# A change to a kernel

A Trainium2 kernel in raw Bass. Each change is traced through the code before it is run; then its result is given, and at the end why.

## The inputs

From the reference program:

~~~python
D_MODEL = 1024
BATCH = 1
SEQ = 256
DEPTH = 1
DEC_BATCH = 8
DEC_SEQ = 1
PAST_LEN = 2048
PAGE_SIZE = 128
D_CONV = D_MODEL
CONV_W = 3
D_SSM = D_MODEL
SSM_H = 16
SSM_GROUPS = D_SSM // SSM_H
STATE_N = 64
DT_MIN = 0.001
DT_MAX = 0.1
N_EXPERTS = 64
TOP_K = 8
N_ROUTE_GROUPS = 8
TOPK_GROUPS = 4
D_EXPERT = 256
D_SHARED = 256
ROUTED_SCALE = 2.5
LN_EPS = 1e-5
ALPHA = (2.0 * DEPTH) ** 0.25
BETA = (8.0 * DEPTH) ** -0.25
D_IN = 3 * D_CONV + D_SSM + 2 * D_MODEL
kernel_name = "hybrid_shortconv_s5_moe_decode_step"
F32 = jnp.float32
~~~

The reference program's inputs, by name, type and shape:

~~~text
x_prompt: float32 [1, 256, 1024]
x_sample: float32 [8, 1, 1024]
state_conv: float32 [1, 8, 2, 1024]
state_ssm_re: float32 [1, 8, 64, 64]
state_ssm_im: float32 [1, 8, 64, 64]
w_in: float32 [1, 1024, 6144]
b_in: float32 [1, 6144]
conv_w: float32 [1, 3, 1024]
w_conv_out: float32 [1, 1024, 1024]
a_re: float32 [1, 64, 64]
a_im: float32 [1, 64, 64]
log_dt: float32 [1, 64]
ssm_b_re: float32 [1, 64, 64, 16]
ssm_b_im: float32 [1, 64, 64, 16]
ssm_c_re: float32 [1, 64, 16, 64]
ssm_c_im: float32 [1, 64, 16, 64]
ssm_d: float32 [1, 1024]
w_glu: float32 [1, 1024, 1024]
b_glu: float32 [1, 1024]
w_ssm_out: float32 [1, 1024, 1024]
w_o: float32 [1, 1024, 1024]
ln1_g: float32 [1, 1024]
ln1_b: float32 [1, 1024]
w_router: float32 [1, 1024, 64]
router_bias: float32 [1, 64]
w_gate: float32 [1, 64, 1024, 256]
w_up: float32 [1, 64, 1024, 256]
w_down: float32 [1, 64, 256, 1024]
ws_gate: float32 [1, 1024, 256]
ws_up: float32 [1, 1024, 256]
ws_down: float32 [1, 256, 1024]
ln2_g: float32 [1, 1024]
ln2_b: float32 [1, 1024]
~~~

## The kernel

This version passes the check below. Parts that the changes do not touch are left out, as marked.

~~~python
from contextlib import ExitStack
import numpy as np
import concourse.bass as bass
from concourse import mybir
ALU = mybir.AluOpType
ACT = mybir.ActivationFunctionType
AX = mybir.AxisListType
F32 = mybir.dt.float32
I32 = mybir.dt.int32
BF16 = mybir.dt.bfloat16
P = 128
D = 1024
KC = D // P
LP = 256
NS = 8
T = LP + NS
G, H, N = 64, 16, 64
NT = G * N // P
PB = P // 32
SEG = 64
NSEG = LP // SEG
SS = NS // NSEG
ROW = SEG + SS
HC = KC // 2
E = 64
F = 256
FC = F // P
TOPK, RG, TOPG = 8, 8, 4
EG = E // RG
ROUTED_SCALE = 2.5
EPS = 1e-5
ALPHA = 2.0 ** 0.25
TC = 3
US, CG, XC, BG, GA, GB, CONV, GLU, SSM, OUT = (i * KC for i in range(10))
STRIPS = 10 * KC
RING = 4
UNIT = 2
UNITS = NT // UNIT
TURN_AT = 6
X_FROM = CG + 4
Y_AFTER = [35, 36, 38, 39, 41, 42, 44, 45]
X_PARTS = 4
V_BIN = 0
V_BGLU = V_BIN + 6 * KC
V_CW = V_BGLU + KC
V_D = V_CW + 3 * KC
V_LN = V_D + KC
V_ARE = V_LN + 4 * KC
V_AIM = V_ARE + NT
V_LDT = V_AIM + NT
V_RB = V_LDT + NT
NV = V_RB + E
EXP_C = [1.0 / 5040, 1.0 / 720, 1.0 / 120, 1.0 / 24, 1.0 / 6, 0.5, 1.0, 1.0]
LN2_HI, LN2_LO = 0.693359375, -2.12194440e-4
PI2_A, PI2_B, PI2_C = 6.28125, 1.9350051879882812e-03, 3.0199159819567e-07
MAGIC = 12582912.0
GONE = -1e30
class Steps:
    def __init__(self, eng, sem):
        self.eng, self.sem, self.n = eng, sem, 0
    def did(self, ins):
        ins.then_inc(self.sem, 1)
        self.n += 1
        return self.n
    def settle(self):
        self.eng.wait_ge(self.sem, self.n)
def build(nc, x_t, w_front, vecs, b_sm, c_sm, h0, conv_state, w_router, w_gu, w_dn,
          o_y, o_conv_p, o_conv_s, o_ssm_p, o_ssm_s):
    with ExitStack() as ctx:
        def sb(name, shape, dt=F32):
            return ctx.enter_context(nc.sbuf_tensor(name, shape, dt))
        def sem(name):
            return ctx.enter_context(nc.semaphore(name))
        def carve(flat, *shapes):
            at, out = 0, []
            for shape in shapes:
                n = int(np.prod(shape))
                names = "abcd"[:len(shape)]
                v = flat[:, at:at + n].rearrange(f"p ({' '.join(names)}) -> p {' '.join(names)}", **{m: k for m, k in zip(names, shape)})
                out.append(v)
                at += n
            assert at <= flat.shape[1], (at, flat.shape)
            return out
        SL = 64
        SLOTS = 4
        PAIRS = E // 2
        BIG = float(1 << 20)
        GU_BANK = 0
        SUM_BANKS = (1, 7, 4, 5)
        SUMS = len(SUM_BANKS)
        MEAN_BANK, SQUARE_BANK = (4, 2), (7, 6)
        SHARED_BANKS = (7, 4, 5, 1)
        LAST_BANKS = (3, 6, 1, 7, 0, 5, 4, 3)
        vec = sb("vec", [P, NV])
        ident = sb("ident", [P, P])
        ones = sb("ones", [P, P])
        tri = sb("tri", [P, P])
        tri16 = sb("tri16", [P, P], BF16)
        ones16 = sb("ones16", [P, P], BF16)
        mu = sb("mu", [P, 3, T])
        sml = sb("sml", [P, 24, NT])
# ... lines 102 to 104 left out
        xT = sb("xT", [P, KC, T])
        us = sb("us", [P, KC, T])
        cgb = sb("cgb", [P, KC, T])
        xcb = sb("xcb", [P, KC, T])
        bgb = sb("bgb", [P, KC, T])
        ring = sb("ring", [P, RING, KC, P])
# ... lines 111 to 127 left out
        top8, cmp, before, scores_t = carve(x_rows, (TC, RG, 8), (TC, RG, RG), (RG, RG), (2 * P,))
# ... lines 129 to 132 left out
        SLOT_PAIRS = ((4, 5), (0, 1), (2, 3))
        DOWN_PAIRS = ((4, 5), (0, 1), (2, 3), (7, 5), (0, 1), (2, 3))
# ... lines 135 to 139 left out
        S, = carve(s_flat.bitcast(BF16), (2, TC, 2 * SL))
        sw, = carve(sw_flat.bitcast(BF16), (2, T))
        pk, = carve(pk_flat.bitcast(BF16), (TC, E))
        wr_g = y_flat[:, D:D + KC * E].rearrange("p (k e) -> p k e", k=KC)
        HT = T - P
        logits_t = y_flat[:, D + KC * E:D + KC * E + HT]
        sw_last, channel_sum, sw_sums = carve(xT[:].rearrange("p k t -> p (k t)"), (T,), (T,), (2, T))
        meta, dest, gain, row_sum = carve(sml[:].rearrange("p a t -> p (a t)"), (2, 2), (2, 1), (2, 1), (2, 1))
        r_, x1, sq = xcb[:], cgb[:], us[:]
        acc = x1
        tok = [P, P, NS]
        x_dram = nc.dram_tensor("x_rows_dram", [T, D], F32, kind="Internal").ap()
        tokid = small[:, 0:TC]
        router_bias = sml[:, 23, 0:1]
        psum = ctx.enter_context(nc.psum_tensor("banks", [P, 8, 512], F32))
        Y_BANK = (4, 5)
        X_BANKS = (psum[:, 0:2], psum[:, 2:4], psum[:, 4:6])
        scores_in = psum[:].rearrange("p b f -> p (b f)")[:, 6 * 512 - E:6 * 512 - E + TC * E].rearrange("p (c e) -> p c e", c=TC)
        s_vec, s_b, s_c, s_h0, s_cst = (sem(n) for n in ("vec_loaded", "b_loaded", "c_loaded", "h0_loaded", "cst_loaded"))
        slot_loaded = [sem(f"slot{i}_loaded") for i in range(RING)]
        x_in = [sem(f"x_part{i}_loaded") for i in range(X_PARTS)]
        second_strip = [sem(f"second_strip_half{h}_loaded") for h in range(2)]
        strips_done = sem("strips_done")
        bank_free = [sem(f"bank{i}_free") for i in range(2)]
# ... lines 164 to 192 left out
        m_ready = sem("m_ready")
        conv_stored = sem("conv_stored")
        ssm_stored = sem("ssm_stored")
        centered = sem("centered")
        squared = sem("squared")
        stat_out = sem("stat_out")
        var_ready = sem("var_ready")
        std_ready = sem("std_ready")
        x1_ready = sem("x1_ready")
        logits_ready = sem("logits_ready")
        scores_ready = sem("scores_ready")
        gained = sem("router_gained")
        bias_out = sem("router_bias_out")
# ... lines 206 to 210 left out
        router_loaded = sem("router_loaded")
# ... lines 212 to 260 left out
        def over_segments(table, k):
            return table[:, UNIT * k:UNIT * k + UNIT].rearrange("p (o t) s -> p o t s", o=1).broadcast_to([P, NSEG, UNIT, SEG])
        def by_segments(ap):
            return ap.rearrange("p t (g s) -> p g t s", s=SEG)
        def half_prod(k, i):
            return (prod, prod_odd)[k // 2 % 2][:, k % 2, i].rearrange("p (g t s) -> p g t s", t=UNIT, s=SEG)
        def with_sine(c, u, r):
            return prod[:, c % 2, 2 * u + r].rearrange("p (g t s) -> p g t s", t=UNIT, s=SEG)
        def prompt_part(r, k):
            return xt[:, r, :, UNIT * k:UNIT * k + UNIT, 0:SEG]
        def samples(ap):
            return ap.rearrange("p t (g i) -> p g t i", i=SS)
        with nc.Block() as block:
            PER_TURN = 6
            TURNS = (PAIRS - 2) // PER_TURN
            MORE = (6, 5, 5, 6)
            MOST = TURNS + sum(MORE)
            assert 2 + PER_TURN * TURNS == PAIRS and len(MORE) == T // SL
            def n_turns(eng):
                eng.wait_ge(lists_ready, 1)
                return eng.value_load(rounds[0:1, 0:1], min_val=TURNS, max_val=MOST)
            HALVES = [slice(D // 2 * h, D // 2 * (h + 1)) for h in range(2)]
            @block.sync
            def _(sp):
                for i in range(X_PARTS):
                    part = slice(KC // X_PARTS * i, KC // X_PARTS * (i + 1))
                    sp.dma_start(xT[:, part], x_t[:, part]).then_inc(x_in[i], 16)
                    sp.dma_start(ring[:, 0, part], w_front[0, :, P * part.start:P * part.stop]).then_inc(x_in[i], 16)
                    if i == 0:
                        sp.dma_start(vec[:], vecs).then_inc(s_vec, 16)
                for h in range(2):
                    sp.dma_start(ring[:, 1, HC * h:HC * h + HC], w_front[1, :, P * HC * h:P * HC * (h + 1)]).then_inc(second_strip[h], 16)
                sp.dma_start(ring[:, 2], w_front[2]).then_inc(slot_loaded[2], 16)
                sp.dma_start(b_in_sm, b_sm).then_inc(s_b, 16)
                sp.dma_start(ring[:, 3], w_front[3]).then_inc(slot_loaded[3], 16)
                sp.dma_start(h0s, h0).then_inc(s_h0, 16)
                sp.dma_start(cst[:], conv_state).then_inc(s_cst, 16)
                sp.dma_start(cS, c_sm).then_inc(s_c, 16)
                def load_gu(s, w, halves=range(2)):
                    for h in halves:
                        sp.dma_start(gu[s][:, HC * h:HC * h + HC], w[:, HC * 2 * F * h:HC * 2 * F * (h + 1)]).then_inc(gu_in[s][h], 16)
                parts = [("gu", 2, 0), ("dn", 2, 0), ("gu", 3, 1), ("dn", 3, 1), ("gu", 0, 4), ("dn", 4, 2), ("gu", 4, 2), ("dn", 5, 3), ("gu", E, 3), ("dn", E, 6)]
                for n in range(RING, STRIPS):
                    sp.wait_ge(strips_done, n - RING + 1)
                    sp.dma_start(ring[:, n % RING], w_front[n]).then_inc(slot_loaded[n % RING], 16)
                    if n == CONV + RING:
                        sp.wait_ge(u_ready, 1)
                        sp.dma_start(o_conv_p, cgb[:, :, LP - 2:LP]).then_inc(conv_stored, 16)
                        sp.dma_start(o_conv_s[:, :, 0], cst[:, :, 1]).then_inc(conv_stored, 16)
                        sp.dma_start(o_conv_s[:, :, 1], cgb[:, :, LP:T]).then_inc(conv_stored, 16)
                    if n == GLU + 2:
                        sp.wait_ge(fin_ready, 4)
                        sp.dma_start(o_ssm_p, sml[:, 18:20]).then_inc(ssm_stored, 16)
                        sp.dma_start(o_ssm_s, h0s).then_inc(ssm_stored, 16)
                        sp.wait_ge(y_ready_ssm, KC)
                        sp.dma_start(wr, w_router).then_inc(router_loaded, 16)
                    if n > GLU + 2 and n % 2 == 0 and parts:
                        kind, e, s = parts.pop(0)
                        if s == 4:
                            sp.wait_ge(ssm_stored, 16 * 2)
                        if kind == "gu":
                            load_gu(s, w_gu[e])
                        else:
                            sp.dma_start(dn[s], w_dn[e]).then_inc(dn_in[s], 16)
                sp.wait_ge(strips_done, STRIPS)
                load_gu(5, w_gu[1])
                sp.dma_start(dn[4], w_dn[0]).then_inc(dn_in[4], 16)
                sp.wait_ge(stat_out, 2)
                sp.dma_start(dn[5], w_dn[1]).then_inc(dn_in[5], 16)
                sp.wait_ge(x1_scaled, KC)
                sp.dma_start(dn[7], w_dn[6]).then_inc(dn_in[7], 16)
                for c in range(TC):
# ... lines 333 to 339 left out
                def refill(it, slots, downs, experts):
                    for h, through in enumerate((gu_mid, gu_done)):
                        sp.wait_ge(through, it + 1)
                        for s, e in zip(slots, experts):
                            sp.dma_start(gu[s][:, HC * h:HC * h + HC], w_gu[bass.ds(e, 1), :, HC * 2 * F * h:HC * 2 * F * (h + 1)].rearrange("o p f -> (o p) f")).then_inc(gu_in[s][h], 16)
                    sp.wait_ge(dn_done, it + 1)
                    for s, e in zip(downs, experts):
                        if s is not None:
                            sp.dma_start(dn[s], w_dn[bass.ds(e, 1)].rearrange("o p f -> (o p) f")).then_inc(dn_in[s], 16)
# ... lines 349 to 362 left out
            def _(pool):
                st = Steps(pool, pool_own)
                st.did(pool.memset(ones[:], 1.0))
                st.did(pool.memset(ones16[:], 1.0))
                st.settle()
                pool.affine_select(out=ident[:], in_=ones[:], pattern=[[-1, P]], compare_op=ALU.is_equal,
                                   fill=0.0, base=0, channel_multiplier=1).then_inc(ident_ready, 1)
                pool.affine_select(out=tri[:], in_=ones[:], pattern=[[1, P]], compare_op=ALU.is_gt,
                                   fill=0.0, base=0, channel_multiplier=-1).then_inc(before_ready, 1)
                pool.wait_ge(s_c, 16)
                pool.tensor_scalar(cS[:, 1], cS[:, 1], -1.0, None, ALU.mult).then_inc(negc_ready, 1)
                for k in range(UNITS):
                    pool.wait_ge(demod_done, k + 1)
                    pool.tensor_tensor(prompt_part(0, k), half_prod(k, 0), half_prod(k, 1), ALU.add)
                    pool.tensor_tensor(prompt_part(1, k), half_prod(k, 2), half_prod(k, 3), ALU.subtract).then_inc(xt_made, 1)
                pool.wait_ge(bx_ready, 2 * UNITS)
                pool.tensor_scalar(c_re_neg, cS[:, 0], -1.0, None, ALU.mult).then_inc(negc_ready, 1)
                pool.wait_ge(scanned, 1)
                for r in range(2):
                    pool.tensor_copy(samples(h0s[:, r]), xt[:, r, :, :, SEG:ROW]).then_inc(fin_ready, 1)
                pool.wait_ge(router_loaded, 16)
                pool.wait_ge(y_ready_ssm, KC)
                for k in range(KC):
                    pool.tensor_scalar(wr_g[:, k], wr[:, k], vec[:, V_LN + k:V_LN + k + 1], None, ALU.mult).then_inc(gained, 1)
                pool.wait_ge(strips_done, STRIPS)
                pool.affine_select(out=before, in_=ones[:, 0:RG * RG].rearrange("p (g h) -> p g h", g=RG), pattern=[[1, RG], [-1, RG]],
                                   compare_op=ALU.is_gt, fill=0.0, base=0, channel_multiplier=0).then_inc(before_ready, 1)
                for b in range(2):
                    pool.wait_ge(bank_free[b], STRIPS // 2)
                for u in range(2):
                    pool.iota(iota[:, u].rearrange("p (a c b) -> p a c b", a=2, c=8), pattern=[[32, 2], [1 - 2 * u, 8], [8, 4]], base=7 * u,
                              channel_multiplier=0, allow_small_or_imprecise_dtypes=True).then_inc(iotas_ready, 1)
                pool.iota(tokid, pattern=[[P, TC]], base=1, channel_multiplier=1, allow_small_or_imprecise_dtypes=True).then_inc(iotas_ready, 1)
                pool.iota(token_no, pattern=[[1, T]], base=1, channel_multiplier=0, allow_small_or_imprecise_dtypes=True).then_inc(numbers_ready, 1)
                pool.wait_ge(rows_stored, 16 * TC)
                pool.wait_ge(gathers_cleared, 1)
                last_x = pool.to_reg(T - 1)
                def gather(u):
                    pool.sem_inc(rows_moved, 1)
                    pool.indirect_dma_start(x_rows, None, x_dram, bass.IndirectOffsetOnAxis(ap=idx[:, u:u + 1], axis=0),
                                            bounds_check=last_x, oob_is_err=False).then_inc(gathered[u], 16)
                for u in range(2):
                    pool.wait_ge(idx_ready, u + 1)
                    if u:
                        pool.wait_ge(turned, 1)
                    gather(u)
                turns = n_turns(pool)
                def gather_next(it, u):
                    pool.wait_ge(idx_ready, it + 3)
                    pool.wait_ge(turned, it + 2)
                    gather(u)
                with pool.Fori(0, turns) as q:
                    for k in range(PER_TURN):
                        gather_next(q * PER_TURN + k, k % 2)
            @block.scalar
            def _(act):
                act.wait_ge(before_ready, 1)
                act.activation(tri16[:], tri[:], ACT.Copy).then_inc(tri_ready, 1)
                act.wait_ge(angles_ready, 1)
                act.activation(sml[:, 8:10], sml[:, 8:10], ACT.Sin).then_inc(sines_ready, 1)
                act.wait_ge(s_vec, 16)
                def projected(n, out, func):
                    act.wait_ge(strips_done, n + 1)
                    act.activation(out[:, n % KC], psum[:, 6 + n % 2, 0:T], func,
                                   bias=vec[:, V_BIN + n:V_BIN + n + 1]).then_inc(bank_free[n % 2], 1)
                for n in range(US, TURN_AT):
                    projected(n, us, ACT.Identity)
# ... lines 430 to 446 left out
                act.activation(us[:], us[:], ACT.Gelu_apprx_tanh).then_inc(z_ready, 1)
                for n in range(GLU, SSM):
                    act.wait_ge(strips_done, n + 1)
                    act.activation(xcb[:, n % KC], psum[:, 6 + n % 2, 0:T], ACT.Sigmoid,
                                   bias=vec[:, V_BGLU + n % KC:V_BGLU + n % KC + 1]).then_inc(bank_free[n % 2], 1)
                def squares(nth, src):
                    for n in range(KC):
                        act.wait_ge(centered, nth * KC + n + 1)
                        act.activation(sq[:, n], src[:, n], ACT.Square).then_inc(squared, 1)
                    act.wait_ge(var_ready, nth + 1)
                    act.activation(mu[:, 1], mu[:, 0], ACT.Abs_reciprocal_sqrt).then_inc(std_ready, 1)
                squares(0, r_)
                act.activation(sml[0:1, 22, 0:1], ones[0:1, 0:1], ACT.Sigmoid)
                act.wait_ge(bias_out, 1)
                act.activation(router_bias, psum[:, 1, 0:1], ACT.Copy).then_inc(bias_ready, 1)
                act.wait_ge(scores_cleared, 1)
                act.wait_ge(bias_ready, 1)
                act.wait_ge(logits_scaled, 2)
                act.activation(scores_t[:, 0:HT], logits_t, ACT.Sigmoid, bias=router_bias).then_inc(scores_ready, 1)
                for n in range(KC):
                    act.wait_ge(x1_scaled, n + 1)
                    act.activation(x1[:, n], x1[:, n], ACT.Identity, bias=vec[:, V_LN + KC + n:V_LN + KC + n + 1]).then_inc(x1_ready, 1)
                for c in range(TC):
                    act.wait_ge(xrow_turned, c + 1)
                    act.activation(xrow[c][0:tok[c]], psum[0:tok[c], 2 * (c % 2):2 * (c % 2) + 2].rearrange("p b f -> p (b f)"), ACT.Copy).then_inc(xrow_ready, 1)
                act.wait_ge(picks_ready, 1)
                act.activation(x_rows.rearrange("p (k m) -> p k m", m=P), ones[:].rearrange("p (o m) -> p o m", o=1).broadcast_to([P, KC, P]),
                               ACT.Copy, scale=0.0).then_inc(gathers_cleared, 1)
                turns = n_turns(act)
                def rows_in(it):
                    act.wait_ge(turned, it)
                    act.activation(xg.rearrange("p (b k) s -> p b (k s)", b=2), psum[:, 2:4], ACT.Copy).then_inc(xg_ready, 1)
# ... lines 479 to 484 left out
                for n in range(KC):
                    act.activation(acc[:, n], x1[:, n], ACT.Copy, scale=ALPHA).then_inc(acc_ready, 1)
                def visit(it, u, first=False, last=False):
                    act.wait_ge(gu_done, it + 1)
                    if first:
# ... lines 490 to 497 left out
                    if last:
                        act.wait_ge(gain_ready, it + 1)
                        for h, half in enumerate(HALVES):
                            act.wait_ge(last_dn, h + 1)
                            act.activation(y_rest[:, half], psum[:, 4 + h, :], ACT.Copy, scale=gain[:, u]).then_inc(last_rows, 1)
                        return
                    act.wait_ge(dn_done, it + 1)
                    act.wait_ge(gain_ready, it + 1)
                    act.activation(y_terms[:, 0], psum[:, 4:6].rearrange("p b f -> p (b f)"), ACT.Copy, scale=gain[:, u]).then_inc(first_term, 1)
                    act.wait_ge(rest_ready, it + 1)
                    act.activation(y_terms[:, 1], y_rest, ACT.Copy).then_inc(second_term, 1)
# ... lines 509 to 514 left out
                for n in range(KC):
                    act.wait_ge(y_scaled, n + 1)
                    act.activation(x1[:, n], x1[:, n], ACT.Identity, bias=vec[:, V_LN + 3 * KC + n:V_LN + 3 * KC + n + 1]).then_inc(y_ready, 1)
            @block.vector
            def _(dve):
                st = Steps(dve, dve_own)
                def do(ins):
                    st.did(ins)
                    st.settle()
                V = vec
                a_re, a_im, ldt = (V[:, c:c + NT] for c in (V_ARE, V_AIM, V_LDT))
                S_ = [sml[:, i] for i in range(24)]
                dt_, ard, aid, mag, lr, li, fr, fi = S_[0:8]
                sin_, cos_, t0, t1, t2, t3 = S_[8:14]
                def exp(out, x):
                    do(dve.tensor_scalar(t0, x, 1.4426950408889634, MAGIC, ALU.mult, ALU.add))
                    do(dve.tensor_scalar(t0, t0, -MAGIC, None, ALU.add))
                    do(dve.tensor_scalar(t0, t0, -126.0, 127.0, ALU.max, ALU.min))
                    do(dve.scalar_tensor_tensor(t1, t0, -LN2_HI, x, ALU.mult, ALU.add))
                    do(dve.scalar_tensor_tensor(t1, t0, -LN2_LO, t1, ALU.mult, ALU.add))
                    do(dve.tensor_scalar(t2, t1, EXP_C[0], None, ALU.mult))
                    for c in EXP_C[1:-1]:
                        do(dve.scalar_tensor_tensor(t2, t2, c, t1, ALU.add, ALU.mult))
                    do(dve.tensor_scalar(t3.bitcast(I32), t0, 127.0, 8388608.0, ALU.add, ALU.mult))
                    do(dve.scalar_tensor_tensor(out, t2, EXP_C[-1], t3, ALU.add, ALU.mult))
# ... lines 540 to 570 left out
                def wide(v, m):
                    return v.rearrange("p (t o) -> p t o", o=1).broadcast_to([P, NT, m])
# ... lines 573 to 666 left out
                def turned_forward(k):
                    ct, sn = over_segments(cosT, k), over_segments(sinT, k)
                    g_re, g_im = prompt_part(0, k), prompt_part(1, k)
                    c = UNIT * k // PB
                    u = k % (PB // UNIT)
                    st.did(dve.tensor_tensor(with_sine(c, u, 0), g_im, sn, ALU.mult))
                    do(dve.tensor_tensor(with_sine(c, u, 1), g_re, sn, ALU.mult))
                    dve.tensor_tensor(g_re, g_re, ct, ALU.mult)
                    dve.tensor_tensor(g_im, g_im, ct, ALU.mult).then_inc(rot_done, 1)
                def skip_added(c):
                    dve.wait_ge(y_ready_ssm, c + 1)
                    y = psum[:, Y_BANK[c % 2], 0:T].rearrange("p (g s) -> p g s", s=ROW)
                    u_p = us[:, c, 0:LP].rearrange("p (g s) -> p g s", s=SEG)
                    u_s = us[:, c, LP:T].rearrange("p (g i) -> p g i", i=SS)
                    skip = V[:, V_D + c:V_D + c + 1]
                    dve.scalar_tensor_tensor(u_p, u_p, skip, y[:, :, 0:SEG], ALU.mult, ALU.add)
                    dve.scalar_tensor_tensor(u_s, u_s, skip, y[:, :, SEG:ROW], ALU.mult, ALU.add).then_inc(y_used, 1)
                def convolution():
                    for b in range(2):
                        dve.wait_ge(bank_free[b], BG // 2)
                    dve.wait_ge(s_cst, 16)
                    do(dve.tensor_tensor(cgb[:], cgb[:], xcb[:], ALU.mult))
                    dve.sem_inc(u_ready, 1)
                    def cw(k, n):
                        return V[:, V_CW + k * KC + n:V_CW + k * KC + n + 1]
# ... lines 692 to 702 left out
                    for b in range(2):
                        dve.wait_ge(bank_free[b], GA // 2)
                    do(dve.tensor_tensor(xcb[:], xcb[:], bgb[:], ALU.mult))
                    dve.sem_inc(v_ready, 1)
# ... lines 707 to 713 left out
                    skip_added(c_)
                for b in range(2):
                    dve.wait_ge(bank_free[b], CONV // 2)
                for n in range(CONV, GLU):
                    dve.wait_ge(strips_done, n + 1)
                    dve.tensor_tensor(bgb[:, n % KC], psum[:, 6 + n % 2, 0:T], gab[:, n % KC], ALU.mult).then_inc(bank_free[n % 2], 1)
                dve.wait_ge(z_ready, 1)
                dve.wait_ge(conv_stored, 16 * 3)
                for n in range(GLU, SSM):
                    dve.wait_ge(bank_free[n % 2], n // 2 + 1)
                    dve.tensor_tensor(cgb[:, n % KC], us[:, n % KC], xcb[:, n % KC], ALU.mult).then_inc(glu_ready, 1)
                for n in range(SSM, OUT):
                    c_ = n % KC
                    dve.wait_ge(strips_done, n + 1)
                    dve.tensor_tensor(gbb[:, c_], psum[:, 6 + n % 2, 0:T], gbb[:, c_], ALU.mult).then_inc(bank_free[n % 2], 1)
                    dve.wait_ge(bank_free[n % 2], n // 2 + 1)
                    dve.tensor_tensor(bgb[:, c_], gbb[:, c_], bgb[:, c_], ALU.add).then_inc(m_ready, 1)
                for n in range(OUT, STRIPS):
                    dve.wait_ge(strips_done, n + 1)
                    dve.scalar_tensor_tensor(xcb[:, n % KC], xT[:, n % KC], ALPHA, psum[:, 6 + n % 2, 0:T], ALU.mult, ALU.add).then_inc(bank_free[n % 2], 1)
                for b in range(2):
                    dve.wait_ge(bank_free[b], STRIPS // 2)
                def center(nth, src, n):
                    dve.wait_ge(stat_out, 2 * nth + 1)
                    dve.scalar_tensor_tensor(src[:, n], psum[:, MEAN_BANK[nth], 0:T], -1.0 / D, src[:, n], ALU.mult, ALU.add).then_inc(centered, 1)
                def deviation(nth):
                    dve.wait_ge(centered, KC * (nth + 1))
                    dve.wait_ge(stat_out, 2 * nth + 2)
                    do(dve.tensor_scalar(mu[:, 0], psum[:, SQUARE_BANK[nth], 0:T], 1.0 / D, EPS, ALU.mult, ALU.add))
                    dve.sem_inc(var_ready, 1)
                    dve.wait_ge(std_ready, nth + 1)
                    do(dve.scalar_tensor_tensor(mu[:, 2], mu[:, 1], -0.5, mu[:, 0], ALU.mult, ALU.mult))
                    do(dve.tensor_tensor(mu[:, 2], mu[:, 2], mu[:, 1], ALU.mult))
                    do(dve.scalar_tensor_tensor(mu[:, 0], mu[:, 2], 1.5, mu[:, 1], ALU.add, ALU.mult))
                biased, masked, left, picked = (rt[:, i] for i in range(4))
                gs, rank, cnt = (group[:, i] for i in range(3))
                total, cm, over = small[:, 30:33], small[:, 33:34], small[:, 34:38]
                def constants():
                    dve.memset(scores_t, 0.5).then_inc(scores_cleared, 1)
                    dve.wait_ge(iotas_ready, 3)
                    st.did(dve.memset(pk, 0.0))
                    st.did(dve.tensor_copy(val[:, :, :, 1, 0], tokid[:, 0:1].rearrange("p (c o) -> p c o", o=1).broadcast_to([P, TC, E])))
                    st.did(dve.memset(val[:, :, :, 1, 2], 0.0))
                    for c in range(TC):
                        st.did(dve.memset(val[:, c, :, 1, 1], float(P * c)))
                for n in range(KC):
                    center(0, r_, n)
                constants()
                deviation(0)
                dve.wait_ge(logits_ready, 1)
                for half, tokens in enumerate((slice(0, HT), slice(P, T))):
                    rows = slice(E * half, E * half + E)
                    dve.tensor_tensor(logits_t[rows], psum[rows, 0, 0:HT], mu[rows, 0, tokens], ALU.mult).then_inc(logits_scaled, 1)
                for n in range(KC):
                    dve.scalar_tensor_tensor(x1[:, n], r_[:, n], vec[:, V_LN + n:V_LN + n + 1], mu[:, 0], ALU.mult, ALU.mult).then_inc(x1_scaled, 1)
                dve.wait_ge(scores_turned, 1)
                rb = vec[:, V_RB:V_RB + E].rearrange("p (o e) -> p o e", o=1).broadcast_to([P, TC, E])
# ... lines 771 to 805 left out
                do(dve.tensor_reduce(cm, psum[:, 6, TC * E:TC * E + E], AX.X, ALU.max))
                def select(u, pair, nth):
                    p2 = pos[:, :, bass.ds(pair * 2, 2)]
                    dve.tensor_tensor(S[:, u].rearrange("p c (j s) -> p c j s", j=2),
                                      iota[:, u].rearrange("p (c j s) -> p c j s", c=1, j=1).broadcast_to([P, TC, 2, SL]),
                                      p2.rearrange("p c (j s) -> p c j s", s=1).broadcast_to([P, TC, 2, SL]), ALU.is_equal).then_inc(select_ready, 1)
                    dve.wait_ge(select_ready, nth)
                    dve.tensor_scalar(p2, p2, -float(SL), None, ALU.add).then_inc(shifted, 1)
                def number(u, base):
                    dve.wait_ge(dve_idx, base + 2)
                    dve.tensor_scalar(dest[:, u], meta[:, u, 1:2], 0.0, BIG, ALU.is_equal, ALU.mult).then_inc(dve_idx, 1)
                    dve.wait_ge(dve_idx, base + 3)
                    dve.scalar_tensor_tensor(idx[:, u:u + 1], meta[:, u, 1:2], -1.0, dest[:, u], ALU.add, ALU.add).then_inc(idx_ready, 1)
                def indices(u, base):
                    for j in range(2):
                        h = slice(SL * j, SL * j + SL)
                        dve.tensor_reduce(meta[h, u], psum[h, 6, 6 * j:6 * j + 6].rearrange("p (q v) -> p q v", q=2), AX.X, ALU.add).then_inc(dve_idx, 1)
                    number(u, base)
                for u in range(2):
# ... lines 825 to 859 left out
                def add(n, first, bank):
                    dve.wait_ge(combined, first + (n + 1))
                    dve.tensor_tensor(acc[:, n], acc[:, n], psum[:, bank, 0:T], ALU.add).then_inc(added, 1)
                def visit(it, u, before=None, last=False):
                    dve.wait_ge(idx_ready, it + 1)
                    dve.tensor_scalar(sw_last if last else sw[:, u], token_no, meta[:, u, 1:2], None, ALU.is_equal).then_inc(sw_ready, 1)
                    dve.tensor_copy(gain[:, u], meta[:, u, 0:1]).then_inc(gain_ready, 1)
                    if not last:
# ... lines 868 to 903 left out
                dve.wait_ge(shared_added, 1)
                dve.tensor_reduce(channel_sum, acc.rearrange("p k t -> p t k"), AX.X, ALU.add).then_inc(channels_summed, 1)
                for h, half in enumerate(HALVES):
                    dve.wait_ge(last_rows, h + 1)
# ... lines 908 to 916 left out
                for n in range(KC):
                    dve.scalar_tensor_tensor(x1[:, n], acc[:, n], vec[:, V_LN + 2 * KC + n:V_LN + 2 * KC + n + 1], mu[:, 0], ALU.mult, ALU.mult).then_inc(y_scaled, 1)
            @block.tensor
            def _(pe):
                def strip(n, rhs, rhs_ready=None, between=None):
                    if n >= 2:
                        pe.wait_ge(slot_loaded[n % RING], 16 * (n // RING + (0 if n % RING < 2 else 1)))
                        pe.wait_ge(bank_free[n % 2], n // 2)
                    for k in range(KC):
                        if rhs_ready is not None:
                            pe.wait_ge(rhs_ready, k + 1)
                        if n == 0 and k % (KC // X_PARTS) == 0:
                            pe.wait_ge(x_in[k // (KC // X_PARTS)], 16 * 2)
                        if n == 1 and k % HC == 0:
                            pe.wait_ge(second_strip[k // HC], 16)
                        ins = pe.matmul(psum[:, 6 + n % 2, 0:T], ring[:, n % RING, k], rhs[:, k], start=(k == 0), stop=(k == KC - 1))
                        if k == KC - 1:
                            ins.then_inc(strips_done, 1)
                        if between is not None:
                            between(k)
                def state_inputs(c, r):
                    nth = 4 * c + 2 * r
                    if r == 0:
                        pe.wait_ge(bank_free[c % 2], c // 2 + 1)
                    if nth > 1:
                        pe.wait_ge(bx_used, nth - 1)
                    for i in range(PB):
                        rows = slice(32 * i, 32 * i + 32)
                        ins = pe.matmul(X_BANKS[(nth + i // UNIT) % 3][:, i % UNIT, 0:T], bT[rows, r, c, :], us[rows, c, :], start=True, stop=True)
                        if i % UNIT == UNIT - 1:
                            ins.then_inc(bx_ready, 1)
# ... lines 948 to 961 left out
                def keep_warm(n, bank):
                    for _ in range(n):
                        pe.matmul(psum[:, bank, 0:P], ident[:], ident[:], start=True, stop=True)
# ... lines 965 to 976 left out
                    def inputs_between(k, n=n):
                        if k % HC == HC - 1:
                            state_inputs(n - X_FROM, k // HC)
# ... lines 980 to 990 left out
                for n in range(GLU, SSM):
                    strip(n, us)
                for n in range(SSM, OUT):
                    strip(n, cgb, rhs_ready=glu_ready if n == SSM else None)
                def column_sum(k, src, bank):
                    return pe.matmul(psum[:, bank, 0:T], ones[:], src[:, k], start=(k == 0), stop=(k == KC - 1))
                def sum_residual(k):
                    pe.wait_ge(bank_free[(OUT + k) % 2], (OUT + k) // 2 + 1)
                    return column_sum(k, r_, MEAN_BANK[0])
                for n in range(OUT, STRIPS):
                    strip(n, bgb, rhs_ready=m_ready if n == OUT else None)
                    if n > OUT:
                        sum_residual(n - 1 - OUT)
                sum_residual(KC - 1).then_inc(stat_out, 1)
                def sum_squares(nth):
                    for k in range(KC):
                        pe.wait_ge(squared, nth * KC + k + 1)
                        ins = column_sum(k, sq, SQUARE_BANK[nth])
                    ins.then_inc(stat_out, 1)
                pe.wait_ge(router_loaded, 16)
                for k in range(KC):
                    for half in range(2):
                        ins = pe.matmul(psum[E * half:E * half + E, 1, 0:1], wr[:, k], vec[:, V_LN + KC + k:V_LN + KC + k + 1], start=(k == 0), stop=(k == KC - 1))
                ins.then_inc(bias_out, 1)
                sum_squares(0)
                pe.wait_ge(gained, KC)
                for k in range(KC):
                    for half, tokens in enumerate((slice(0, HT), slice(P, T))):
                        ins = pe.matmul(psum[E * half:E * half + E, 0, 0:HT], wr_g[:, k], r_[:, k, tokens], start=(k == 0), stop=(k == KC - 1))
                ins.then_inc(logits_ready, 1)
                def turn_scores():
                    pe.wait_ge(scores_ready, 1)
                    for c, (half, at) in enumerate(((0, 0), (1, 0), (1, P))):
                        rows = slice(E * half, E * half + E)
                        ins = pe.transpose(scores_in[:, c], scores_t[rows, at:at + P], ident[rows, rows])
                    ins.then_inc(scores_turned, 1)
                def shared_in(f, first, end):
                    for k in range(first, end):
                        ins = pe.matmul(psum[:, SHARED_BANKS[f], 0:T], gu[3][:, k, f * P:f * P + P], x1[:, k], start=(k == 0), stop=(k == KC - 1))
                    if end == KC:
                        ins.then_inc(shared_gu, 1)
                    return ins
                def turn_x1(c, k):
                    return pe.transpose(psum[0:tok[c], 2 * (c % 2) + k // 4, (k % 4) * P:(k % 4) * P + P], x1[:, k, c * P:c * P + tok[c]], ident[:])
# ... lines 1035 to 1056 left out
                def select_part(u, q, out):
                    for c in range(TC):
                        ins = pe.matmul(psum[:, 6, 0:6], S[:, u, c], val[:, c, u * 2:u * 2 + 2, q], start=(c == 0), stop=(c == TC - 1))
                    ins.then_inc(out, 1)
                def select(u, pair):
                    for c in range(TC):
                        ins = pe.matmul(psum[:, 6, 0:12], S[:, u, c], val[:, c, bass.ds(pair * 2, 2)].rearrange("p e q v -> p (e q v)"), start=(c == 0), stop=(c == TC - 1))
                    ins.then_inc(selected, 1)
                def turn():
                    for k in range(KC):
                        ins = pe.transpose(psum[:, 2 + k // 4, (k % 4) * P:(k % 4) * P + P], x_rows[:, k * P:k * P + P], ident[:])
                    ins.then_inc(turned, 1)
# ... lines 1069 to 1087 left out
                def combine_chunk(n, u, bank, shared=False):
                    for term in range(3):
                        ins = pe.matmul(psum[:, bank, 0:T], y_terms[:, term, n * P:n * P + P], sw[:, u], start=(term == 0 and not shared), stop=(term == 2))
                    ins.then_inc(combined, 1)
                def shared_down(n, bank, alone=False):
                    for f in range(FC):
                        ins = pe.matmul(psum[:, bank, 0:T], dn[6][:, f, n * P:n * P + P], hT[:, f], start=(f == 0), stop=(alone and f == FC - 1))
                    return ins
                def combine(u, first, shared):
                    for n in range(KC):
                        if n >= SUMS:
                            pe.wait_ge(added, first + (n - SUMS + 2))
                        if n == shared:
                            pe.wait_ge(dn_in[6], 16)
                            shared_down(n, SUM_BANKS[n % SUMS])
                        combine_chunk(n, u, SUM_BANKS[n % SUMS], shared=(n == shared))
# ... lines 1104 to 1147 left out
                def turn_of_pairs(q, shared):
                    for k in range(1, 1 + PER_TURN):
                        visit(q * PER_TURN + k, k % 2, SLOT_PAIRS[k % 3], DOWN_PAIRS[k % 6], q * 32 + (16 * (k // 3) + 16), q * 16 + (16 if k == 3 else 32),
                              before=q * (PER_TURN * KC) + KC * (k - 1), gathers=q * 48 + 16 * ((k + 1) // 2 + 1), shared=k if shared else None)
# ... lines 1152 to 1159 left out
                def combine_last(n):
                    pe.wait_ge(last_rows, 1 + n // HC)
                    pe.matmul(psum[:, LAST_BANKS[n], 0:T], y_rest[:, n * P:n * P + P], sw_last, start=True, stop=True).then_inc(combined, 1)
                def mean_of(src, start=False, stop=False):
                    return pe.matmul(psum[:, MEAN_BANK[1], 0:T], ones[:], src, start=start, stop=stop)
# ... lines 1165 to 1179 left out
def kernel(x_prompt, x_sample, state_conv, state_ssm_re, state_ssm_im,
# ... lines 1181 to 1186 left out
    def a(x):
        return np.asarray(x)
    def chunks(v):
        return np.moveaxis(a(v).reshape(v.shape[:-1] + (KC, P)), -1, 0)
    def strips(w):
        return a(w).reshape(KC, P, -1, P).transpose(2, 1, 0, 3)
    def by_state(v):
        v = a(v).reshape(v.shape[:-2] + (NT, P))
        return np.moveaxis(v, -1, 0)
# ... lines 1196 to 1216 left out
    def experts_in(g, u, n):
        w = np.concatenate([a(g).reshape(n, KC, P, F), a(u).reshape(n, KC, P, F)], axis=3)
        return w.transpose(0, 2, 1, 3).reshape(n, P, KC * 2 * F)
    def experts_out(w, n):
        return a(w).reshape(n, FC, P, D).transpose(0, 2, 1, 3).reshape(n, P, FC * D)
# ... lines 1222 to 1236 left out
    for name in arrays:
        arrays[name] = np.ascontiguousarray(arrays[name])
        args[name] = nc.dram_tensor(name, arrays[name].shape, F32, kind="ExternalInput").ap()
    for name, shape in outs.items():
        args[name] = nc.dram_tensor(name, shape, F32, kind="ExternalOutput").ap()
# ... lines 1242 to 1252 left out
~~~

## The check

Each version is built for the chip and then run in the instruction-level simulator with its race detector on. The run must end, and the outputs must be finite and agree with the reference within bounds. A version can fail by a data race, a semaphore race, a deadlock, NaN or inf, wrong values, a read of memory that it has not written, or a refusal by the build. The simulator fills memory that was never written with NaN and refuses most reads of bytes that still belong to an earlier tile.

## Change 1, to the kernel above

~~~diff
--- before.py
+++ after.py
@@ -147,6 +147,7 @@
         meta, dest, gain, row_sum = carve(sml[:].rearrange("p a t -> p (a t)"), (2, 2), (2, 1), (2, 1), (2, 1))
         r_, x1, sq = xcb[:], cgb[:], us[:]
         acc = x1
+        strip_sums, weight_sum, eps = (sml[:].rearrange("p a t -> p (a t)")[:, a:b] for a, b in ((0, KC * KC), (2 * NT, 2 * NT + KC), (22 * NT + 1, 22 * NT + 2)))
         tok = [P, P, NS]
         x_dram = nc.dram_tensor("x_rows_dram", [T, D], F32, kind="Internal").ap()
         tokid = small[:, 0:TC]
@@ -196,7 +197,8 @@
         centered = sem("centered")
         squared = sem("squared")
         stat_out = sem("stat_out")
-        var_ready = sem("var_ready")
+        weights_summed = sem("out_weights_summed")
+        mean_parts = sem("first_mean_parts_ready")
         std_ready = sem("std_ready")
         x1_ready = sem("x1_ready")
         logits_ready = sem("logits_ready")
@@ -270,6 +272,8 @@
             return xt[:, r, :, UNIT * k:UNIT * k + UNIT, 0:SEG]
         def samples(ap):
             return ap.rearrange("p t (g i) -> p g t i", i=SS)
+        def strip_count(n):
+            return 16 * (n // RING + (0 if n % RING < 2 else 1))
         with nc.Block() as block:
             PER_TURN = 6
             TURNS = (PAIRS - 2) // PER_TURN
@@ -302,6 +306,8 @@
                 parts = [("gu", 2, 0), ("dn", 2, 0), ("gu", 3, 1), ("dn", 3, 1), ("gu", 0, 4), ("dn", 4, 2), ("gu", 4, 2), ("dn", 5, 3), ("gu", E, 3), ("dn", E, 6)]
                 for n in range(RING, STRIPS):
                     sp.wait_ge(strips_done, n - RING + 1)
+                    if n - RING >= OUT:
+                        sp.wait_ge(weights_summed, n - RING - OUT + 1)
                     sp.dma_start(ring[:, n % RING], w_front[n]).then_inc(slot_loaded[n % RING], 16)
                     if n == CONV + RING:
                         sp.wait_ge(u_ready, 1)
@@ -323,6 +329,7 @@
                         else:
                             sp.dma_start(dn[s], w_dn[e]).then_inc(dn_in[s], 16)
                 sp.wait_ge(strips_done, STRIPS)
+                sp.wait_ge(weights_summed, KC)
                 load_gu(5, w_gu[1])
                 sp.dma_start(dn[4], w_dn[0]).then_inc(dn_in[4], 16)
                 sp.wait_ge(stat_out, 2)
@@ -450,11 +457,12 @@
                     act.activation(xcb[:, n % KC], psum[:, 6 + n % 2, 0:T], ACT.Sigmoid,
                                    bias=vec[:, V_BGLU + n % KC:V_BGLU + n % KC + 1]).then_inc(bank_free[n % 2], 1)
                 def squares(nth, src):
+                    act.activation(sml[0:1, 22, 0:1], ones[0:1, 0:1], ACT.Abs_reciprocal_sqrt)
                     for n in range(KC):
                         act.wait_ge(centered, nth * KC + n + 1)
-                        act.activation(sq[:, n], src[:, n], ACT.Square).then_inc(squared, 1)
-                    act.wait_ge(var_ready, nth + 1)
-                    act.activation(mu[:, 1], mu[:, 0], ACT.Abs_reciprocal_sqrt).then_inc(std_ready, 1)
+                        act.activation(sq[:, n], src[:, n], ACT.Square, scale=D ** -0.5).then_inc(squared, 1)
+                    act.wait_ge(stat_out, 2 * nth + 2)
+                    act.activation(mu[:, 1], psum[:, SQUARE_BANK[nth], 0:T], ACT.Abs_reciprocal_sqrt, bias=eps).then_inc(std_ready, 1)
                 squares(0, r_)
                 act.activation(sml[0:1, 22, 0:1], ones[0:1, 0:1], ACT.Sigmoid)
                 act.wait_ge(bias_out, 1)
@@ -717,30 +725,52 @@
                 for n in range(CONV, GLU):
                     dve.wait_ge(strips_done, n + 1)
                     dve.tensor_tensor(bgb[:, n % KC], psum[:, 6 + n % 2, 0:T], gab[:, n % KC], ALU.mult).then_inc(bank_free[n % 2], 1)
+                st.did(dve.memset(eps, EPS))
+                do(dve.tensor_reduce(mu[:, 2], xT[:].rearrange("p k t -> p t k"), AX.X, ALU.add))
+                do(dve.tensor_scalar(mu[:, 2], mu[:, 2], ALPHA, None, ALU.mult))
                 dve.wait_ge(z_ready, 1)
                 dve.wait_ge(conv_stored, 16 * 3)
                 for n in range(GLU, SSM):
                     dve.wait_ge(bank_free[n % 2], n // 2 + 1)
                     dve.tensor_tensor(cgb[:, n % KC], us[:, n % KC], xcb[:, n % KC], ALU.mult).then_inc(glu_ready, 1)
+                def sum_weights(n):
+                    dve.wait_ge(slot_loaded[n % RING], strip_count(n))
+                    dve.tensor_reduce(strip_sums.rearrange("p (n k) -> p n k", n=KC)[:, n - OUT], ring[:, n % RING], AX.X, ALU.add).then_inc(weights_summed, 1)
+                def sum_inputs(first, end):
+                    for k in range(first, end):
+                        do(dve.scalar_tensor_tensor(mu[:, 2], bgb[:, k], weight_sum[:, k:k + 1], mu[:, 2], ALU.mult, ALU.add))
+                def residual(n):
+                    dve.wait_ge(strips_done, n + 1)
+                    dve.scalar_tensor_tensor(xcb[:, n % KC], xT[:, n % KC], ALPHA, psum[:, 6 + n % 2, 0:T], ALU.mult, ALU.add).then_inc(bank_free[n % 2], 1)
                 for n in range(SSM, OUT):
                     c_ = n % KC
                     dve.wait_ge(strips_done, n + 1)
                     dve.tensor_tensor(gbb[:, c_], psum[:, 6 + n % 2, 0:T], gbb[:, c_], ALU.mult).then_inc(bank_free[n % 2], 1)
                     dve.wait_ge(bank_free[n % 2], n // 2 + 1)
                     dve.tensor_tensor(bgb[:, c_], gbb[:, c_], bgb[:, c_], ALU.add).then_inc(m_ready, 1)
-                for n in range(OUT, STRIPS):
-                    dve.wait_ge(strips_done, n + 1)
-                    dve.scalar_tensor_tensor(xcb[:, n % KC], xT[:, n % KC], ALPHA, psum[:, 6 + n % 2, 0:T], ALU.mult, ALU.add).then_inc(bank_free[n % 2], 1)
+                    if n + 3 >= OUT:
+                        sum_weights(n + 3)
+                dve.wait_ge(m_ready, KC)
+                for n in range(OUT, STRIPS - 1):
+                    residual(n)
+                    if n + 3 < STRIPS:
+                        sum_weights(n + 3)
+                    if n + 3 == STRIPS - 1:
+                        dve.wait_ge(weights_summed, KC)
+                        do(dve.tensor_reduce(weight_sum, strip_sums.rearrange("p (n k) -> p k n", n=KC), AX.X, ALU.add))
+                        sum_inputs(0, 3)
+                    if n + 2 == STRIPS - 1:
+                        sum_inputs(3, KC)
+                        dve.sem_inc(mean_parts, 1)
                 for b in range(2):
-                    dve.wait_ge(bank_free[b], STRIPS // 2)
+                    dve.wait_ge(bank_free[b], STRIPS // 2 - b)
                 def center(nth, src, n):
                     dve.wait_ge(stat_out, 2 * nth + 1)
                     dve.scalar_tensor_tensor(src[:, n], psum[:, MEAN_BANK[nth], 0:T], -1.0 / D, src[:, n], ALU.mult, ALU.add).then_inc(centered, 1)
                 def deviation(nth):
                     dve.wait_ge(centered, KC * (nth + 1))
                     dve.wait_ge(stat_out, 2 * nth + 2)
-                    do(dve.tensor_scalar(mu[:, 0], psum[:, SQUARE_BANK[nth], 0:T], 1.0 / D, EPS, ALU.mult, ALU.add))
-                    dve.sem_inc(var_ready, 1)
+                    do(dve.tensor_scalar(mu[:, 0], psum[:, SQUARE_BANK[nth], 0:T], EPS, None, ALU.add))
                     dve.wait_ge(std_ready, nth + 1)
                     do(dve.scalar_tensor_tensor(mu[:, 2], mu[:, 1], -0.5, mu[:, 0], ALU.mult, ALU.mult))
                     do(dve.tensor_tensor(mu[:, 2], mu[:, 2], mu[:, 1], ALU.mult))
@@ -756,8 +786,14 @@
                     st.did(dve.memset(val[:, :, :, 1, 2], 0.0))
                     for c in range(TC):
                         st.did(dve.memset(val[:, c, :, 1, 1], float(P * c)))
-                for n in range(KC):
+                dve.wait_ge(stat_out, 1)
+                do(dve.scalar_tensor_tensor(mu[:, 1], xT[:, KC - 1], -ALPHA * D, psum[:, MEAN_BANK[0], 0:T], ALU.mult, ALU.add))
+                for n in range(KC - 1):
                     center(0, r_, n)
+                dve.wait_ge(strips_done, STRIPS)
+                dve.scalar_tensor_tensor(r_[:, KC - 1], mu[:, 1], -1.0 / D, psum[:, 6 + (STRIPS - 1) % 2, 0:T], ALU.mult, ALU.add).then_inc(centered, 1)
+                dve.wait_ge(centered, KC)
+                dve.sem_inc(bank_free[(STRIPS - 1) % 2], 1)
                 constants()
                 deviation(0)
                 dve.wait_ge(logits_ready, 1)
@@ -920,7 +956,7 @@
             def _(pe):
                 def strip(n, rhs, rhs_ready=None, between=None):
                     if n >= 2:
-                        pe.wait_ge(slot_loaded[n % RING], 16 * (n // RING + (0 if n % RING < 2 else 1)))
+                        pe.wait_ge(slot_loaded[n % RING], strip_count(n))
                         pe.wait_ge(bank_free[n % 2], n // 2)
                     for k in range(KC):
                         if rhs_ready is not None:
@@ -994,30 +1030,28 @@
                     strip(n, cgb, rhs_ready=glu_ready if n == SSM else None)
                 def column_sum(k, src, bank):
                     return pe.matmul(psum[:, bank, 0:T], ones[:], src[:, k], start=(k == 0), stop=(k == KC - 1))
-                def sum_residual(k):
-                    pe.wait_ge(bank_free[(OUT + k) % 2], (OUT + k) // 2 + 1)
-                    return column_sum(k, r_, MEAN_BANK[0])
                 for n in range(OUT, STRIPS):
+                    if n == STRIPS - 1:
+                        pe.wait_ge(mean_parts, 1)
+                        pe.matmul(psum[:, MEAN_BANK[0], 0:T], ones[:], mu[:, 2], start=True, stop=True).then_inc(stat_out, 1)
                     strip(n, bgb, rhs_ready=m_ready if n == OUT else None)
-                    if n > OUT:
-                        sum_residual(n - 1 - OUT)
-                sum_residual(KC - 1).then_inc(stat_out, 1)
                 def sum_squares(nth):
                     for k in range(KC):
                         pe.wait_ge(squared, nth * KC + k + 1)
                         ins = column_sum(k, sq, SQUARE_BANK[nth])
                     ins.then_inc(stat_out, 1)
+                sum_squares(0)
+                pe.wait_ge(router_loaded, 16)
+                pe.wait_ge(gained, KC)
+                for k in range(KC):
+                    for half, tokens in enumerate((slice(0, HT), slice(P, T))):
+                        ins = pe.matmul(psum[E * half:E * half + E, 0, 0:HT], wr_g[:, k], r_[:, k, tokens], start=(k == 0), stop=(k == KC - 1))
+                ins.then_inc(logits_ready, 1)
                 pe.wait_ge(router_loaded, 16)
                 for k in range(KC):
                     for half in range(2):
                         ins = pe.matmul(psum[E * half:E * half + E, 1, 0:1], wr[:, k], vec[:, V_LN + KC + k:V_LN + KC + k + 1], start=(k == 0), stop=(k == KC - 1))
                 ins.then_inc(bias_out, 1)
-                sum_squares(0)
-                pe.wait_ge(gained, KC)
-                for k in range(KC):
-                    for half, tokens in enumerate((slice(0, HT), slice(P, T))):
-                        ins = pe.matmul(psum[E * half:E * half + E, 0, 0:HT], wr_g[:, k], r_[:, k, tokens], start=(k == 0), stop=(k == KC - 1))
-                ins.then_inc(logits_ready, 1)
                 def turn_scores():
                     pe.wait_ge(scores_ready, 1)
                     for c, (half, at) in enumerate(((0, 0), (1, 0), (1, P))):
~~~

### Trace

**Step 1. Hunks in order.**
- h1: names `strip_sums` (sml columns 0..63), `weight_sum` (64..71) and `eps` (column 705); NT = 32.
- h2: drops `var_ready`; adds `weights_summed` and `mean_parts`.
- h3: `strip_count(n)`.
- h4: the sync queue waits on `weights_summed` before reusing a ring slot of strips 72 and up.
- h5: waits `weights_summed` ≥ 8 before `load_gu(5)`.
- h6: ScalarE `squares`: dummy table load into sml[0:1,22,0:1], squares scaled by D^-0.5, reciprocal root taken straight from SQUARE_BANK with bias `eps`.
- h7: VectorE builds the channel sum in mu[:,2]; the last strip's residual is dropped; `deviation` only adds EPS.
- h8: VectorE centers chunks 0..6, then chunk 7 straight out of PSUM, then a `sem_inc` on bank_free[1].
- h9: TensorE uses `strip_count`, which is the same expression.
- h10: TensorE drops `sum_residual`, issues one mean matmul to bank 4 before strip 79, and moves the router-bias matmuls behind the logits.

**Step 2. sml aliases (h1).** Do the new columns collide? Column 705 is beside the dummy's 704 and clear of router_bias at 736. `meta` to `row_sum` take columns 0..9 and are used much later, by which time `weight_sum` and `strip_sums` are dead. Rows 0..2 held `dt_`, `ard`, `aid` of the early arithmetic. Rows 18:20 go to `o_ssm_p` and are not touched. The users of row 22 in left-out lines are not visible; nothing printed collides.

**Step 3. Is `eps` written before ScalarE reads it?** `st.did(dve.memset(eps, EPS))` is followed by a `do(...)`, whose `settle` waits for both increments. VectorE raises `centered` only after that, and ScalarE waits on `centered` before its reciprocal root. Ordered.

**Step 4. The arithmetic of the early mean.** Strip n holds ring[:, slot, k] as lhsT, with input channel on the partition and output channel along the free axis. `sum_weights` reduces the 128 outputs to [P, KC], stored at row n − OUT; `weight_sum` then sums the eight rows for each k. So mu[:,2] = ALPHA·Σx_k + Σ bgb_k·weight_sum_k, and the ones matmul sums partitions. That equals the sum over channels of the residual. For chunk 7: mu[:,1] = S − ALPHA·D·x7; times −1/D plus the strip's PSUM gives ALPHA·x7 + psum − S/D. Correct as algebra. The square scale gives (D^-0.5·v)² = v²/D, which matches dropping 1/D in `deviation`.

**Step 5. Can the new waits lock?** VectorE sums strips 72, 73, 74 in iterations 69..71, then 75..79 in iterations 72..76. The sync queue at n = 76 needs `weights_summed` ≥ 1, and at n = 79 it needs 4 (strips 72..75), the fourth coming in iteration 72. VectorE's sum of 76 in iteration 73 needs that load, whose conditions are strips_done ≥ 73 and `weights_summed` ≥ 1, both already met. The sum of 79 in iteration 76 needs strips_done ≥ 76, also met. `mean_parts` is raised in iteration 77, which needs strips_done ≥ 78; TensorE waits for it before strip 79, after strip 78. No cycle.

**Step 6. Ring reads against reuse (h4, h5).** Slot 0 is overwritten by strip 76 only after the sum of 72, by the sync queue's wait. `load_gu(5)` waits for all eight sums. TensorE's strip 79 comes after `mean_parts`, so a strips_done of 80 also implies that VectorE has finished reading the ring and bgb. Closed.

**Step 7. bank_free counts.** VectorE waits bank_free[0] ≥ 40 and bank_free[1] ≥ 39. Strip 78 supplies the 40th on bank 0, and strip 77 the 39th on bank 1. The 40th on bank 1 comes from `dve.sem_inc(bank_free[(STRIPS - 1) % 2], 1)`, after `centered` ≥ 8. The Pool engine's iotas wait for 40, and `constants()` waits for those iotas only after the `sem_inc`, so no lock.

**Step 8. Who may write the last strip's PSUM bank before chunk 7 is read?** Strip 79 goes to `psum[:, 6 + n % 2, 0:T]`, which is bank 7. Formerly VectorE emptied it in the residual loop before any centering. Now the read is
`dve.scalar_tensor_tensor(r_[:, KC - 1], mu[:, 1], -1.0 / D, psum[:, 6 + (STRIPS - 1) % 2, 0:T], ...)`,
placed after centers 0..6 and after `dve.wait_ge(strips_done, STRIPS)`.
The square sums go to `SQUARE_BANK[nth]`. From `MEAN_BANK, SQUARE_BANK = (4, 2), (7, 6)`, nth = 0 gives bank 7 too, over the same columns 0:T and all 128 partitions.

**Step 9. Does a wait separate them?** TensorE, directly after strip 79, runs `sum_squares(0)`. Its first trip waits only `pe.wait_ge(squared, 1)` and issues `column_sum(0, sq, 7)` with start=True. `squared` = 1 comes from ScalarE's square of chunk 0, which waits only `centered` ≥ 1, that is VectorE's center of chunk 0. The VectorE read of bank 7 is the eighth centering. Only trip k = 7 waits `squared` ≥ 8 and is ordered behind it; trips 0..6 are not. The removed `sum_residual` carried the wait `bank_free[1]` ≥ 40 for k = 7, which kept TensorE behind the emptying of bank 7. `strip` has no later call to wait on it, and the router matmuls that used to sit between have moved behind.

**Step 10. How does it play out?** The mean matmul precedes strip 79, so centers 0..6 and the first squares can run while TensorE is still in strip 79. When strip 79 ends, VectorE is released to read bank 7 by strips_done = 80, and TensorE at once begins overwriting bank 7. If VectorE is later than that, the whole of strip 79's product is gone before it is read. The Trainium skill's PSUM page says that two engines on one bank and quadrant at the same time raise a collision, with no hardware arbitration. Program order on TensorE does nothing for VectorE. The suspicion stands as a fault.

**Step 11. The remaining places.** mu[:,1] is written by VectorE, read by its chunk 7 step, then overwritten by ScalarE only after stat_out ≥ 2, which needs all eight squares; ordered. mu[:,1] is read after `do`, which settles. The bias matmuls write bank 1 behind logits in bank 0, and ScalarE waits `bias_out` after the reciprocal root; the bias matmuls do not wait for that root. The bias of `eps` is a [P,1] SBUF operand, legal for ScalarE with a PSUM input.

**Step 12. Weighing.** Algebra, slots, semaphore counts and progress hold. The conflict on bank 7 between TensorE's first square sums and VectorE's read of strip 79 has no ordering on any schedule. The race detector should report it before values are compared; corrupted chunk 7 values are the secondary consequence. The forecast is a data race on PSUM bank 7.

Verdict before the run: it fails with a data race (chance of passing: 4 in 100).

### Result

The version failed with a data race.

~~~text
PsumBankConflict: PSUM bank conflict (core 0): DVE READ(banks) and the earlier PE WRITE(banks) both use PSUM bank 7, partitions 0-31, and nothing orders them: the earlier instruction is PE instruction #859 and engine DVE is only synchronized with PE instructions through #858.
Prior Instruction I-3731 :  PE Matmult wait:S[squared]>=1 out=[dt.float32@banks_set+3584:[[4096, 128], [1, 264]]] in=[dt.float32@us_set:[[2112, 128], [1, 264]], dt.float32@ones_set:[[128, 128], [1, 128]]] start_tensor_calc=True stop_tensor_calc=False tile_size=(128, 128) tile_position=(0, 0) 
Current Instruction I-1837 : DVE TensorScalarPtr wait:S[strips_done]>=80 out=[dt.float32@xcb_set+1848:[[2112, 128], [1, 264]]] in=[dt.float32@mu_set+264:[[792, 128], [1, 264]], -0.0009765625, dt.float32@banks_set+3584:[[4096, 128], [1, 264]]] op0=AluOpType.mult reverse0=False op1=AluOpType.add reverse1=False apply_transpose=False is_tensor_scalar_addr=False is_scalar_tensor_tensor=True is_tensor_tensor_scan=False negate_second_output=False  update:S[centered]++1
~~~

## Trying a fix

Steps 8 and 9 found it: PE #859, waiting `squared` >= 1, against VectorE's bank 7 read behind `strips_done` >= 80. TensorE needs `bank_free[1]` >= 40. Step 11 missed a sibling: after `stat_out`, ScalarE and VectorE both read `SQUARE_BANK[nth]`; `std_ready` must separate them.

~~~diff
--- before.py
+++ after.py
@@ -771,6 +771,6 @@
                     dve.wait_ge(centered, KC * (nth + 1))
                     dve.wait_ge(stat_out, 2 * nth + 2)
+                    dve.wait_ge(std_ready, nth + 1)
                     do(dve.tensor_scalar(mu[:, 0], psum[:, SQUARE_BANK[nth], 0:T], EPS, None, ALU.add))
-                    dve.wait_ge(std_ready, nth + 1)
                     do(dve.scalar_tensor_tensor(mu[:, 2], mu[:, 1], -0.5, mu[:, 0], ALU.mult, ALU.mult))
                     do(dve.tensor_tensor(mu[:, 2], mu[:, 2], mu[:, 1], ALU.mult))
@@ -1041,4 +1041,5 @@
                         ins = column_sum(k, sq, SQUARE_BANK[nth])
                     ins.then_inc(stat_out, 1)
+                pe.wait_ge(bank_free[(STRIPS - 1) % 2], STRIPS // 2)
                 sum_squares(0)
                 pe.wait_ge(router_loaded, 16)
~~~

The fortieth `bank_free[1]` increment follows `centered` >= 8, so TensorE starts the squares only after chunk 7 is read. That chain needs strip 79 but no square sum, so no cycle arises. ScalarE raises `std_ready` without VectorE's `mu[:, 0]`, so moving that wait is also safe. The remaining risk is the moved router-bias matmuls: a left-out buffer may reuse `wr` sooner than they read it. Chance of passing: 82 in 100.

The patched version passed the check.

The pass confirms that the waits order bank 7 and cause no lock; the patched version was not run on a chip. The patch cures the fault. It gives up overlapping the first seven square sums with centering, and VectorE's `mu[:, 0]` step with ScalarE's root. A separate bank for `SQUARE_BANK[0]` would part the square sums from strip 79 but leave the two reads of the square sums unordered. The `std_ready` move was not run alone. The forecast's reuse of `wr` rested on left-out lines.

## Why change 1 failed

The deciding rule is the Trainium skill's PSUM page: different engines on one bank and quadrant need an order, reads against reads included. Before the change, `sum_residual(KC - 1)` waited for `bank_free[1]` ≥ 40 ahead of any square sum, and ScalarE read `mu[:, 0]` in SBUF. On a chip the page reports errors and wrong reads on a collision, and the start=True matmul could overwrite strip 79's product before it is read.

The trace in hindsight. The forecast of the failure was right. Steps 8 and 9 decided it, and they hold: strip 79 and the first square sums share a bank, with no wait between its reader and the new writer.

One omission: the trace did not ask whether ScalarE's reciprocal root and VectorE's `deviation` could read that bank together. Step 11 looked at ScalarE's read for operand legality. The patched version orders the pair through `std_ready`, but no run tested that pair alone, so whether the check would have stopped on it is open.

The patched version's pass supports step 5's finding that the strip-sum waits do not lock. It also shows no clash in this check at row 22, whose unprinted users step 2 left open.

To carry over. When a change adds or delays a PSUM read, or removes a wait that marked a bank as emptied, list the writers and readers of that bank on other engines that touch the same quadrants, and find the wait that orders each pair, two reads included.
